# Two-branch sequence mixer, top-4 routed expert feed-forward and final normalisation

A Trainium2 kernel in raw Bass, and a series of changes to it. Each change is traced through the code, then its result is given.

The mixer runs three spans of 384 rows on five engines in raw blocks, with semaphores that SP clears at each span's end, and writes `h`, `xn` and router logits. Routing picks four experts per token, ranks the tokens with matmuls and scatters row ids into `table`. For each of 32 experts, `experts` runs a main block of 160 rows and a run-time number of 64-row tails: Pool gathers rows into `xg1` and `xg2`, PE transposes and multiplies, ACT and DVE evacuate PSUM and apply the gate, and Pool scatters the previous block's `yr1` and `yr2`. Cumulative counts such as `x_banks`, `act_made` and `y_rows`, scaled by the block number `blk`, order those engines. `combine` then sums the four expert rows per token through four buffer slots, normalises and stores.

## The inputs

The reference program's inputs, by name, type and shape:

~~~text
x: float32 [1, 1024, 1024]
meta_tokens: float32 [16, 1024]
hg_lb_logits: float32 [2, 512]
norm_mix: float32 [1, 1024]
w_in: float32 [1, 1024, 5128]
hg_norm: float32 [1, 512]
ml_conv_w: float32 [1, 4, 512]
ml_conv_b: float32 [1, 512]
ml_wq: float32 [1, 4, 128, 64]
ml_wk: float32 [1, 4, 128, 64]
ml_wv: float32 [1, 4, 128, 128]
ml_gate_b: float32 [1, 8]
ml_norm: float32 [1, 512]
ml_skip: float32 [1, 512]
w_branch_hg: float32 [1, 512, 1024]
w_branch_ml: float32 [1, 512, 1024]
w_out: float32 [1, 1024, 1024]
norm_ffn: float32 [1, 1024]
router_w: float32 [1, 1024, 32]
router_b: float32 [1, 32]
exp_w_gu: float32 [1, 32, 1024, 2048]
exp_b_gu: float32 [1, 32, 2048]
exp_w_down: float32 [1, 32, 1024, 1024]
exp_b_down: float32 [1, 32, 1024]
norm_final: float32 [1024]
~~~

## The kernel

This version passes the check below. Parts that the changes do not touch are left out, as marked.

~~~python
import numpy as np
import concourse.bass as bass
from concourse import mybir
from contextlib import ExitStack
F32 = mybir.dt.float32
I32 = mybir.dt.int32
U32 = mybir.dt.uint32
ALU = mybir.AluOpType
ACT = mybir.ActivationFunctionType
AX = mybir.AxisListType
P = 128
D = 1024
KD = D // P
META, SEQ = 16, 1024
CH = 128
NCH = 3
SPAN = NCH * CH
NSPAN = 3
ROWS = NSPAN * SPAN
LEAD = ROWS - SEQ
PAD = LEAD - META
H = 4
W = 512
QK = 64
SUB = 16
NSUB = CH // SUB
EPS = 1e-6
NEG = -1e30
BIG = 1e34
E = 32
TOPK = 4
FF = 1024
CAP = 1024
NT = SEQ // P
MAIN, TAIL = 160, 64
TAB = E * CAP + 256
LIMIT, ALPHA = 7.0, 1.702
NOROW = 1 << 20
WC = 256
NRING = 4
C_HQ, C_HF, C_HI, C_HG, C_MM, C_MO, C_IF, C_G0 = 0, 512, 1024, 1536, 2048, 2560, 3072, 3080
C_G1 = C_G0 + D
class Events:
    def __init__(self, nc, ctx):
        self.nc, self.ctx, self.made = nc, ctx, {}
    def __call__(self, name):
        if name not in self.made:
            self.made[name] = self.ctx.enter_context(self.nc.semaphore(name))
        return self.made[name]
class Banks:
    def __init__(self, nbanks):
        self.n, self.at, self.jobs, self.count, self.owner = nbanks, 0, {}, {"A": 0, "D": 0}, {}
        self.total = 0
    def add(self, name, engine, width=1):
        at = self.at if self.at + width <= self.n else 0
        before = [self.owner[b] for b in range(at, at + width) if b in self.owner]
        waits = {}
        for e, c in before:
            waits[e] = max(waits.get(e, 0), c)
        self.count[engine] += 1
        self.total += 1
        for b in range(at, at + width):
            self.owner[b] = (engine, self.count[engine])
        self.at = at + width
        self.jobs[name] = (at, self.total, waits, engine)
    def bank(self, name):
        return self.jobs[name][0]
# ... lines 68 to 135 left out
def build(nc, ins, out, dbg=None):
    with ExitStack() as top:
        ev = Events(nc, top)
        def dram(name, shape, dt=F32):
            return nc.dram_tensor(name, shape, dt, kind="ExternalOutput" if dbg else "Internal").ap()
        d = {
            "h": dram("h_rows", [ROWS, D]),
            "xn": dram("xn_rows", [ROWS, D]),
            "table": dram("row_table", [TAB, 2], I32),
            "y": dram("y_rows", [TOPK * SEQ, D]),
        }
        lg = top.enter_context(nc.sbuf_tensor("lg", [P, NSPAN * NCH, E], F32))
        ident = top.enter_context(nc.sbuf_tensor("ident", [P, P], F32))
# ... lines 149 to 151 left out
def mixer(nc, ins, d, lg, ident, ev):
    with ExitStack() as ctx:
        def sb(name, shape, dt=F32):
            return ctx.enter_context(nc.sbuf_tensor(name, shape, dt))
# ... lines 156 to 168 left out
        VA = P + 2
# ... lines 170 to 199 left out
        ps = ctx.enter_context(nc.psum_tensor("ps", [P, 8, 512], F32))
# ... lines 201 to 203 left out
        J = span_jobs()
        L = weight_chunks()
# ... lines 206 to 212 left out
        def bank(name, parts=P, w=512):
            return ps[0:parts, J.bank(name), 0:w]
# ... lines 215 to 217 left out
        SETUP = ("const", "smallw", "lbs")
# ... lines 219 to 235 left out
        ENGINES = 5
        def span_end(eng, s):
            eng.nop().then_inc(ev("span_ended"), 1)
            eng.wait_ge(ev("span_cleared"), s + 1)
            eng.nop()
        w_in = ins["w_in"].rearrange("l (k p) n -> p (l k) n", p=P)
        wbh = ins["w_branch_hg"].rearrange("l (k p) n -> p (l k) n", p=P)
        wbm = ins["w_branch_ml"].rearrange("l (k p) n -> p (l k) n", p=P)
        w_out = ins["w_out"].rearrange("l (k p) n -> p (l k) n", p=P)
        xin = ins["rows"].rearrange("(i p) n -> p i n", p=P)
        hrows = d["h"].rearrange("(i p) n -> p i n", p=P)
        nrows = d["xn"].rearrange("(i p) n -> p i n", p=P)
        block = ctx.enter_context(nc.Block())
        @block.gpsimd
        def _(pool):
            g = nc.gpsimd
            n = [0]
            def link(ins_):
                n[0] += 1
                ins_.then_inc(ev("pool_const"), 1)
                pool.wait_ge(ev("pool_const"), n[0])
            link(g.memset(ident[:], 0.0))
            link(g.affine_select(out=ident[:], in_=ident[:], compare_op=ALU.not_equal, fill=1.0, base=0,
                                 pattern=[[-1, P]], channel_multiplier=1))
            link(g.memset(mge[:], 0.0))
            link(g.affine_select(out=mge[:], in_=mge[:], compare_op=ALU.is_ge, fill=NEG, base=0,
                                 pattern=[[1, CH]], channel_multiplier=-1))
            link(g.memset(mask[:], 1))
            link(g.affine_select(out=mask[:], in_=mask[:], compare_op=ALU.is_ge, fill=0.0, base=0,
                                 pattern=[[1, CH]], channel_multiplier=-1))
            link(g.memset(keep[:], 1.0))
            link(g.memset(keep[:, 0:1], 0.0))
            link(g.memset(keep4[:], 1.0))
            for c in range(NCH):
                link(g.memset(keep4[:, c * CH:c * CH + 1], 0.0))
            link(g.memset(padneg[:], 0.0))
            link(g.memset(padneg[:, 0:PAD], NEG))
            link(g.memset(sel[:], 0.0))
            link(g.affine_select(out=sel[:], in_=sel[:], compare_op=ALU.not_equal, fill=-1.0, base=0,
                                 pattern=[[-1, H], [0, P]], channel_multiplier=1))
            link(g.memset(ones4[:], 1.0))
            link(g.memset(epsc[:], EPS))
            link(g.memset(sh[:], 0.0))
            link(g.memset(sm[:], 0.0))
            link(g.memset(mst[:], 0.0))
            link(g.memset(mmT[:], 0.0))
            link(g.memset(va[:], 1.0))
            g.memset(sct[:], 0.0).then_inc(ev("const"), 1)
            with pool.Fori(0, NSPAN) as s:
                pool.wait_ge(ev("ps_ready"), J.ready(("xT", KD - 1)))
                pool.wait_ge(ev("bh_ready"), 1)
                g.memset(region[:], 0.0).then_inc(ev("kdec_zero"), 1)
                pool.wait_ge(ev("kdec_zero"), 1)
                for c in range(NCH):
                    if c:
                        pool.wait_ge(ev("ps_ready"), J.ready(("sc", c - 1)))
                    for i in range(NSUB):
                        n_s = (i + 1) * SUB
                        ref = bh[:, :, c * CH + i * SUB + SUB // 2 - 1:c * CH + i * SUB + SUB // 2]
                        g.tensor_tensor(kdec[:, :, i, 0:n_s], ref.broadcast_to([P, H, n_s]),
                                        bh[:, :, c * CH:c * CH + n_s], ALU.subtract).then_inc(ev("kexp_arg"), 1)
                for m in range(8):
                    pool.wait_ge(ev("branches"), m + 1)
                    g.tensor_tensor(merged[:, m], merged[:, m], ml_gated(m), ALU.add).then_inc(ev("merged"), 1)
                span_end(pool, s)
        @block.vector
        def _(dve):
            v = nc.vector
            seq = [0]
            def link(ins_, *also):
# ... lines 306 to 308 left out
                for name in also:
                    dve.sem_inc(ev(name), 1)
            def freed(name):
                assert J.jobs[name][3] == "D"
                dve.sem_inc(ev("D_freed"), 1)
            def ready(name):
                dve.wait_ge(ev("ps_ready"), J.ready(name))
# ... lines 316 to 321 left out
            with dve.Fori(0, NSPAN) as s:
# ... lines 323 to 337 left out
                for j in range(H):
                    link(v.tensor_scalar(conv[:, j], mmT[:, j, 0:SPAN], cw[:, 0, j:j + 1], cb[:, j:j + 1],
                                         ALU.mult, ALU.add))
                    for w in range(1, 4):
                        link(v.scalar_tensor_tensor(conv[:, j], mmT[:, j, w:w + SPAN], cw[:, w, j:j + 1],
                                                    conv[:, j], ALU.mult, ALU.add))
                    dve.sem_inc(ev("conv_lin"), 1)
                for j in range(H):
                    dve.wait_ge(ev("hf_sig"), j + 1)
                    link(v.tensor_scalar(tmp1[:, j], tmp1[:, j], oml[:, j:j + 1], lb[:, j:j + 1], ALU.mult, ALU.add))
                dve.sem_inc(ev("f_ready"), 1)
                link(v.tensor_scalar(kh[:], tmp1, -1.0, 1.0, ALU.mult, ALU.add))
                for j in range(H):
# ... lines 351 to 385 left out
                for c in range(NCH):
                    cs = slice(c * CH, (c + 1) * CH)
                    end = slice((c + 1) * CH - 1, (c + 1) * CH)
                    link(v.tensor_tensor_scan(rm[:, cs], rc[:, cs], rc[:, cs], mst[:, c:c + 1], ALU.max, ALU.max))
                    link(v.tensor_tensor(mst[:, c + 1:c + 2], rb[:, end], rm[:, end], ALU.add))
                    link(v.tensor_scalar(mneg[:, c:c + 1], rm[:, end], -1.0, None, ALU.mult))
                link(v.tensor_tensor(rb[:], rb[:], rm[:], ALU.add), "rows")
                link(v.memset(padneg[:], 0.0))
                dve.wait_ge(ev("row_exps"), 1)
                for c in range(NCH):
                    end = slice((c + 1) * CH - 1, (c + 1) * CH)
                    link(v.tensor_scalar(dwp[:, c], ident[0:H, 0:H], ra[:, end], None, ALU.mult))
                dve.sem_inc(ev("dwp"), 1)
                for i in range(NCH):
                    ready(("vm", i))
# ... lines 401 to 410 left out
                for c in range(NCH):
                    cs = slice(c * CH, (c + 1) * CH)
                    for i in range(NSUB):
                        n_s = (i + 1) * SUB
                        dve.wait_ge(ev("kexp"), c * NSUB + i + 1)
                        link(v.scalar_tensor_tensor(kdec[:, :, i, 0:n_s], kdec[:, :, i, 0:n_s], BIG,
                                                    kh[:, :, c * CH:c * CH + n_s], ALU.min, ALU.mult))
                    dve.sem_inc(ev("kdec"), 1)
                    ready(("mb", c))
                    if c:
                        dve.wait_ge(ev("ps_ready"), J.ready(("intra", c - 1)))
                    for h in range(H):
                        link(v.scalar_tensor_tensor(wgt[:, h], bank(("mb", c)).rearrange("p (h t) -> p h t", h=H)[:, h],
                                                    cols[:, c, 0, h:h + 1], mge[:], ALU.add, ALU.min))
                    dve.sem_inc(ev("wexp_arg"), 1)
                    freed(("mb", c))
                    link(v.tensor_tensor(kw[:], kt[:, c], cols[:, c, 3].rearrange("p (h o) -> p h o", o=1)
# ... lines 428 to 438 left out
                    for h in range(H):
                        link(v.scalar_tensor_tensor(sh[:, h], sh[:, h], ebl[:, h, c:c + 1],
                                                    bank(("ds", c)).rearrange("p (h t) -> p h t", h=H)[:, h],
                                                    ALU.mult, ALU.add))
                    dve.sem_inc(ev("sh_new"), 1)
                    freed(("ds", c))
                    dve.wait_ge(ev("inter_sc"), c + 1)
# ... lines 446 to 451 left out
                    for h in range(H):
                        link(v.scalar_tensor_tensor(sm[:, h, 0:P + 1], sm[:, h, 0:P + 1], wpb[:, c, h:h + 1],
                                                    two(("dm", c), QK)[:, h // 2, h % 2], ALU.mult, ALU.add))
                    dve.sem_inc(ev("sm_new"), 1)
                    freed(("dm", c))
                    den = nd[:, :, P:P + 1].rearrange("p h o -> p (h o)")
                    link(v.scalar_tensor_tensor(hs[:, 0], den, -1.0, den, ALU.mult, ALU.max))
                    link(v.tensor_tensor(hs[:, 0], hs[:, 0], cols[:, c, 2], ALU.max))
                    link(v.reciprocal(hs[:, 0], hs[:, 0]))
                    if c:
# ... lines 462 to 495 left out
                for u in range(4):
                    for i in range(NCH):
# ... lines 498 to 500 left out
                        freed(("wo", u, i))
                dve.sem_inc(ev("h_ready"), 1)
                for i in range(NCH):
                    dve.wait_ge(ev("ss2"), i + 1)
# ... lines 505 to 514 left out
        def _(act):
            a = nc.scalar
            seq = [0]
            def link(ins_, *also):
# ... lines 519 to 521 left out
                for name in also:
                    act.sem_inc(ev(name), 1)
            def freed(name):
                assert J.jobs[name][3] == "A"
                act.sem_inc(ev("A_freed"), 1)
            def ready(name):
                act.wait_ge(ev("ps_ready"), J.ready(name))
            act.wait_ge(ev("lbd"), 1)
            a.activation(lb[:], lb[:], ACT.Sigmoid, scale=-1.0).then_inc(ev("lbs"), 1)
            with act.Fori(0, NSPAN) as s:
# ... lines 532 to 585 left out
                for i in range(NCH):
                    ready(("kt", i))
                    link(a.copy(kt[:, i].rearrange("p h d -> p (h d)"), bank(("kt", i), P, H * QK)), "kt")
                    freed(("kt", i))
                act.wait_ge(ev("rows"), 1)
                for c in range(NCH):
                    cs = slice(c * CH, (c + 1) * CH)
# ... lines 593 to 649 left out
        def _(pe):
# ... lines 651 to 661 left out
            with pe.Fori(0, NSPAN) as s:
# ... lines 663 to 674 left out
                def project(name, u, jobs, kt_, rhs):
                    weights(name, u)
                    for j in range(2):
# ... lines 678 to 681 left out
                        done(last)
                def rows(name, u, jobs, lhs):
                    weights(name, u)
                    for i in range(NCH):
# ... lines 686 to 690 left out
                for name in ("mm", "hf", "hi", "hq", "hg", "mo"):
                    for u in range(2):
                        if name == "hi":
                            rows(name, u, [("hi", u, i) for i in range(NCH)], xT)
                        else:
                            project(name, u, [(name, 2 * u + j) for j in range(2)], KD, xT)
# ... lines 697 to 801 left out
                for u in range(4):
                    rows("wo", u, [("wo", u, i) for i in range(NCH)], merged)
                pe.wait_ge(ev("xn_ready"), NCH)
                for k in range(KD):
# ... lines 806 to 818 left out
        def _(sp):
            for dst, src in small:
                sp.dma_start(dst, src, allow_slow_non_contiguous=True).then_inc(ev("smallw"), 16)
            setup = {"const", "smallw", "lbs", "lbd", "oml", "pool_const", "span_ended", "span_cleared", "span_clearing"}
            with sp.Fori(0, NSPAN) as s:
                sp.dma_start(xrow[:], xin[:, bass.ds(s * NCH, NCH), :]).then_inc(ev("x_loaded"), 16)
                for n, (name, u, c0) in enumerate(L):
                    src = {"b0": wbh, "b1": wbm, "wo": w_out}.get(name, w_in)
                    kt_ = H if name in ("b0", "b1") else KD
                    if n >= NRING:
                        sp.wait_ge(ev("ps_ready"), J.ready(last_use(*L[n - NRING][0:2])))
                    sp.dma_start(ring[:, n % NRING, 0:kt_, :], src[:, :, c0:c0 + WC]).then_inc(ev(f"w_loaded{n % NRING}"), 16)
                sp.wait_ge(ev("h_ready"), 1)
                sp.dma_start(hrows[:, bass.ds(s * NCH, NCH), :], xs).then_inc(ev("rows_stored"), 16)
                sp.wait_ge(ev("xn_ready"), NCH)
                sp.dma_start(nrows[:, bass.ds(s * NCH, NCH), :], xrow[:]).then_inc(ev("rows_stored"), 16)
                sp.wait_ge(ev("rows_stored"), 32)
                sp.nop().then_inc(ev("span_ended"), 1)
                sp.wait_ge(ev("span_ended"), ENGINES * (s + 1))
                sp.nop().then_inc(ev("span_clearing"), 1)
                for name in [m for m in ev.made if m not in setup]:
                    sp.sem_clear(ev(name))
                sp.nop().then_inc(ev("span_cleared"), 1)
def from_routing(nc, ins, d, lg, ident, ev, out):
    with ExitStack() as ctx:
        def sb(name, shape, dt=F32):
            return ctx.enter_context(nc.sbuf_tensor(name, shape, dt))
# ... lines 846 to 853 left out
def routing(nc, ins, d, lg, ident, ev, dest, gw, ntail, biasT, eps2):
    with ExitStack() as ctx:
        def sb(name, shape, dt=F32):
            return ctx.enter_context(nc.sbuf_tensor(name, shape, dt))
# ... lines 858 to 871 left out
        ps = ctx.enter_context(nc.psum_tensor("rps", [P, 4, 512], F32))
        block = ctx.enter_context(nc.Block())
        @block.sync
        def _(sp):
            sp.dma_start(bgu[:], ins["exp_b_gu"].rearrange("l e n -> (l e) n")).then_inc(ev("biases"), 16)
            sp.dma_start(bdn[:], ins["exp_b_down"].rearrange("l e n -> (l e) n")).then_inc(ev("biases"), 16)
            sp.wait_ge(ev("r_blank"), 2)
            sp.dma_start(d["table"].rearrange("(p n) o -> p (n o)", p=P),
                         blank[:].rearrange("p n o -> p (n o)")).then_inc(ev("table_blank"), 16)
        @block.gpsimd
        def _(pool):
            g = nc.gpsimd
            g.memset(blank[:, :, 0:1], 0).then_inc(ev("r_blank"), 1)
            g.memset(blank[:, :, 1:2], NOROW).then_inc(ev("r_blank"), 1)
            g.iota(iota_i[:], pattern=[[1, E]], base=0, channel_multiplier=0).then_inc(ev("r_iota"), 1)
            for k in range(TOPK):
                g.iota(rowid[:, k, :, 0:1], pattern=[[P, NT], [0, 1]], base=LEAD, channel_multiplier=1)\
                    .then_inc(ev("rowid"), 1)
                g.iota(rowid[:, k, :, 1:2], pattern=[[P, NT], [0, 1]], base=k * SEQ, channel_multiplier=1)\
                    .then_inc(ev("rowid"), 1)
            g.memset(eps2[:], EPS)
            g.memset(ones[:], 1.0).then_inc(ev("r_const"), 1)
            g.memset(tri[:], 1.0).then_inc(ev("r_const"), 1)
            pool.wait_ge(ev("r_const"), 2)
            g.affine_select(out=tri[:], in_=tri[:], compare_op=ALU.is_gt, fill=0.0, base=0,
                            pattern=[[1, P]], channel_multiplier=-1).then_inc(ev("r_const"), 1)
            pool.wait_ge(ev("table_blank"), 16)
            pool.wait_ge(ev("dest"), 1)
            pool.wait_ge(ev("rowid"), 2 * TOPK)
            for k in range(TOPK):
                for i in range(NT):
                    g.indirect_dma_start(out=d["table"], out_offset=bass.IndirectOffsetOnAxis(ap=dest[:, k, i:i + 1], axis=0),
                                         in_=rowid[:, k, i], in_offset=None).then_inc(ev("table"), 16)
            pool.wait_ge(ev("table"), 16 * TOPK * NT)
        @block.vector
        def _(dve):
            v = nc.vector
            n = [0]
            def link(ins_):
                n[0] += 1
                ins_.then_inc(ev("r_step"), 1)
                dve.wait_ge(ev("r_step"), n[0])
            for i in range(NT):
                link(v.max(top[:, i], lg[:, NSPAN * NCH - NT + i]))
                link(v.max_index(topi[:, i], top[:, i], lg[:, NSPAN * NCH - NT + i]))
            link(v.tensor_copy(topf[:], topi[:]))
            dve.wait_ge(ev("r_iota"), 1)
            link(v.tensor_copy(iota[:], iota_i[:]))
            link(v.tensor_scalar(ebase[:], iota[:], float(CAP), None, ALU.mult))
            every = iota[:].rearrange("p (o e) -> p o e", o=1).broadcast_to([P, NT, E])
            for k in range(TOPK):
                link(v.tensor_tensor(hot[:, k], every, topf[:, :, k:k + 1].broadcast_to([P, NT, E]), ALU.is_equal))
            link(v.tensor_tensor(chosen[:], hot[:, 0], hot[:, 1], ALU.add))
            for k in range(2, TOPK):
                link(v.tensor_tensor(chosen[:], chosen[:], hot[:, k], ALU.add))
            link(v.memset(before[:, 0], 0.0))
            for i in range(NT):
                link(v.tensor_tensor(before[:, i + 1], before[:, i], chosen[:, i], ALU.add))
            dve.sem_inc(ev("chosen"), 1)
            link(v.tensor_tensor(gw[:], top[:, :, 0:TOPK], top[:, :, 0:1].broadcast_to([P, NT, TOPK]), ALU.subtract))
            dve.sem_inc(ev("gw_arg"), 1)
            dve.wait_ge(ev("gw_exp"), 1)
            link(v.tensor_reduce(wsum[:].rearrange("p t o -> p (t o)"), gw[:], AX.X, ALU.add))
            link(v.reciprocal(wsum[:], wsum[:]))
            link(v.tensor_tensor(gw[:], gw[:], wsum[:].broadcast_to([P, NT, TOPK]), ALU.mult))
            dve.wait_ge(ev("ranks"), 1)
            rank = ps[:, 0, 0:NT * E].rearrange("p (t e) -> p t e", e=E)
            link(v.tensor_tensor(before[:, 0:NT], rank, ebase[:].rearrange("p (o e) -> p o e", o=1)
                                 .broadcast_to([P, NT, E]), ALU.add))
            for k in range(TOPK):
                link(v.tensor_tensor(prod[:], hot[:, k], before[:, 0:NT], ALU.mult))
                link(v.tensor_reduce(destf[:, k], prod[:], AX.X, ALU.add))
            link(v.tensor_copy(dest[:], destf[:]))
            dve.sem_inc(ev("dest"), 1)
            link(v.tensor_copy(cntf[:, 0], ps[0:1, 1, 0:E]))
            link(v.memset(cntf[:, 1], 0.0))
            for m in range(-(-(CAP - MAIN) // TAIL)):
                link(v.scalar_tensor_tensor(cntf[:, 1], cntf[:, 0], float(MAIN + m * TAIL), cntf[:, 1],
                                            ALU.is_gt, ALU.add))
            link(v.tensor_copy(ntail[:], cntf[:, 1]))
            dve.wait_ge(ev("bias_cols"), 1)
            link(v.tensor_copy(biasT[:, 0:12].rearrange("p a e -> p (a e)"), ps[:, 2, 0:12 * E]))
            link(v.tensor_copy(biasT[:, 12:24].rearrange("p a e -> p (a e)"), ps[:, 3, 0:12 * E]))
        @block.scalar
        def _(act):
            act.wait_ge(ev("gw_arg"), 1)
            nc.scalar.activation(gw[:], gw[:], ACT.Exp).then_inc(ev("gw_exp"), 1)
        @block.tensor
        def _(pe):
            t = nc.tensor
            pe.wait_ge(ev("biases"), 32)
            gu = bgu[:].rearrange("e (j p two) -> e two j p", two=2, p=P)
            for n in range(24):
                src = gu[:, n // 8, n % 8] if n < 16 else bdn[:, (n - 16) * P:(n - 15) * P]
                last = t.transpose(ps[:, 2 + n // 12, (n % 12) * E:(n % 12 + 1) * E], src, ident[0:E, 0:E])
            last.then_inc(ev("bias_cols"), 1)
            pe.wait_ge(ev("chosen"), 1)
            pe.wait_ge(ev("r_const"), 3)
            for i in range(NT):
                o = ps[:, 0, i * E:(i + 1) * E]
                t.matmul(o, tri[:], chosen[:, i], start=True, stop=False)
                t.matmul(o, ones[:], before[:, i], start=False, stop=True)
            t.matmul(ps[:, 1, 0:E], ones[:], before[:, NT], start=True, stop=True).then_inc(ev("ranks"), 1)
def experts(nc, ins, d, ident, ev, ntail, biasT):
    with ExitStack() as ctx:
        def sb(name, shape, dt=F32):
            return ctx.enter_context(nc.sbuf_tensor(name, shape, dt))
        NGP, NDP, PC = 4, 2, 512
        wgu = sb("wgu", [P, NGP, KD, PC])
        wdn = sb("wdn", [P, NDP, KD, PC])
        REST = MAIN - P
# ... lines 983 to 987 left out
        sg = sb("sg", [P, 2, MAIN])
        actT = sb("actT", [P, KD, MAIN])
        yT = sb("yT", [P, KD, MAIN])
        yr1, yr2 = sb("yr1", [P, D]), sb("yr2", [REST, D])
        bcol = sb("bcol", [P, 24])
        ps = ctx.enter_context(nc.psum_tensor("eps", [P, 8, 512], F32))
        BANKS = {"x": (0, 1), "gu": (2, 3, 4, 5), "dn": (6, 7), "yr": (1, 0)}
        PIECES = NGP + NDP
        def parts(n):
            return (P, n - P) if n > P else (n // 2, n // 2)
        def bank(kind, k):
            b = BANKS[kind]
            return b[k % len(b)]
        wgu_v = ins["exp_w_gu"].rearrange("l e (k p) n -> p (l e) k n", p=P)
        wdn_v = ins["exp_w_down"].rearrange("l e (k p) n -> p (l e) k n", p=P)
        def over_blocks(eng, name, body, each=None):
            reg = eng.alloc_register(name)
            eng.reg_mov(reg, 0)
            with eng.Fori(0, E) as e:
                if each:
                    each(e)
                more = eng.value_load(ntail[0:1, bass.ds(e, 1)], min_val=0, max_val=-(-(CAP - MAIN) // TAIL))
                with eng.If(more > 0):
                    with eng.Fori(0, more) as i:
                        body(e, TAIL, eng.snap(reg, min_val=0, max_val=512), e * CAP + MAIN + i * TAIL)
                        eng.reg_add(reg, reg, 1)
                with eng.Else():
                    eng.nop()
                body(e, MAIN, eng.snap(reg, min_val=0, max_val=512), e * CAP)
                eng.reg_add(reg, reg, 1)
            return eng.snap(reg, min_val=0, max_val=512)
        block = ctx.enter_context(nc.Block())
        @block.sync
        def _(sp):
            sp.nop().then_inc(ev("pieces_free"), PIECES)
            with sp.Fori(0, E) as e:
                for p in range(PIECES):
                    sp.wait_ge(ev("pieces_free"), e * PIECES + p + 1)
                    if p < NGP:
                        dst, src = wgu[:, p], wgu_v[:, bass.ds(e, 1), :, p * PC:(p + 1) * PC]
                    else:
                        q = p - NGP
                        dst, src = wdn[:, q], wdn_v[:, bass.ds(e, 1), :, q * PC:(q + 1) * PC]
                    sp.nop()
                    sp.dma_start(dst, src.rearrange("p o k n -> p (o k) n")).then_inc(ev(f"piece{p}"), 16)
        @block.gpsimd
        def _(pool):
            g = nc.gpsimd
            def store_rows():
                for src, to in ((yr1, to1), (yr2, to2)):
                    g.indirect_dma_start(out=d["y"], out_offset=bass.IndirectOffsetOnAxis(ap=to[:], axis=0),
                                         in_=src[:], in_offset=None, bounds_check=TOPK * SEQ - 1,
                                         oob_is_err=False).then_inc(ev("y_stored"), 16)
            def body(e, n, blk, row0):
                n1, n2 = parts(n)
                pool.wait_ge(ev("rows"), blk * 32)
                pool.nop().then_inc(ev("pool_turn"), 1)
                g.dma_start(ids1[0:n1], d["table"][bass.ds(row0, n1), :]).then_inc(ev("ids"), 16)
                g.dma_start(ids2[0:n2], d["table"][bass.ds(row0 + n1, n2), :]).then_inc(ev("ids"), 16)
                pool.wait_ge(ev("ids"), blk * 32 + 32)
                pool.wait_ge(ev("x_banks"), blk * 3)
                pool.nop().then_inc(ev("pool_turn"), 1)
                for xg, ids, m in ((xg1, ids1, n1), (xg2, ids2, n2)):
                    g.indirect_dma_start(out=xg[0:m], out_offset=None, in_=d["xn"],
                                         in_offset=bass.IndirectOffsetOnAxis(ap=ids[0:m, 0:1], axis=0))\
                        .then_inc(ev("rows"), 16)
                pool.wait_ge(ev("y_rows"), blk * 4)
                pool.nop().then_inc(ev("pool_turn"), 1)
                store_rows()
                pool.wait_ge(ev("y_stored"), blk * 32 + 32)
                pool.nop().then_inc(ev("pool_turn"), 1)
                for to, ids, m, whole in ((to1, ids1, n1, P), (to2, ids2, n2, REST)):
                    if m < whole:
                        g.memset(to[:], NOROW).then_inc(ev("to_cleared"), 1)
                        g.drain()
                    g.tensor_copy(to[0:m], ids[0:m, 1:2]).then_inc(ev("to_set"), 1)
                pool.wait_ge(ev("to_set"), blk * 2 + 4)
                pool.nop().then_inc(ev("pool_turn"), 1)
            for buf, value in ((to1, NOROW), (to2, NOROW)):
                g.memset(buf[:], value).then_inc(ev("to_set"), 1)
            for buf in (yr1, yr2):
                g.memset(buf[:], 0.0).then_inc(ev("yr_blank"), 1)
            pool.wait_ge(ev("to_set"), 2)
            pool.wait_ge(ev("yr_blank"), 2)
            total = over_blocks(pool, "pool_blk", body)
            pool.wait_ge(ev("y_rows"), total * 4)
            pool.nop().then_inc(ev("pool_turn"), 1)
            store_rows()
            pool.wait_ge(ev("y_stored"), total * 32 + 32)
            pool.nop().then_inc(ev("pool_turn"), 1)
        @block.tensor
        def _(pe):
            t = nc.tensor
            def body(e, n, blk, row0):
                n1, n2 = parts(n)
                def piece_done(name, value):
                    if n == MAIN:
                        pe.wait_ge(ev(name), value)
                        pe.sem_inc(ev("pieces_free"), 1)
                pe.wait_ge(ev("rows"), blk * 32 + 32)
                for m in range(3):
                    if m == 0:
                        pe.wait_ge(ev("y_rows"), blk * 4)
                        pe.nop().then_inc(ev("pe_turn"), 1)
                    if m == 2:
                        pe.wait_ge(ev("xT_made"), blk * 3 + 1)
                        pe.nop().then_inc(ev("pe_turn"), 1)
                    for k in range(3 * m, min(3 * m + 3, KD)):
                        o = ps[:, bank("x", m), (k % 3) * MAIN:(k % 3) * MAIN + n]
                        t.transpose(o[:, 0:n1], xg1[0:n1, k * P:(k + 1) * P], ident[0:n1, 0:n1])
                        last = t.transpose(o[:, n1:n], xg2[0:n2, k * P:(k + 1) * P], ident[0:n2, 0:n2])
                    last.then_inc(ev("x_banks"), 1)
                for jj in range(8):
                    if jj == 0:
                        pe.wait_ge(ev("xT_made"), blk * 3 + 3)
                    pe.wait_ge(ev("gu_read"), blk * 8 + jj + 1)
                    if jj % 2 == 0:
                        pe.wait_ge(ev(f"piece{jj // 2}"), e * 16 + 16)
                    for two in range(2):
                        o = ps[:, bank("gu", jj), two * 256:two * 256 + n]
                        for k in range(KD):
                            c = (jj % 2) * 256 + two
                            last = t.matmul(o, wgu[:, jj // 2, k, c:c + 255:2], xT[:, k, 0:n],
                                            start=k == 0, stop=k == KD - 1)
                    last.then_inc(ev("gu_banks"), 1)
                    if jj and jj % 2 == 0:
                        piece_done("gu_banks", blk * 8 + jj)
                for m in range(3):
                    if m == 0:
                        pe.wait_ge(ev("act_made"), blk * 8 + 8)
                    if m == 2:
                        pe.wait_ge(ev("yT_made"), blk * 3 + 1)
                    for j in range(3 * m, min(3 * m + 3, KD)):
                        if j % 4 == 0:
                            pe.wait_ge(ev(f"piece{NGP + j // 4}"), e * 16 + 16)
                        o = ps[:, bank("dn", m), (j % 3) * MAIN:(j % 3) * MAIN + n]
                        for k in range(KD):
                            last = t.matmul(o, wdn[:, j // 4, k, (j % 4) * P:(j % 4 + 1) * P], actT[:, k, 0:n],
                                            start=k == 0, stop=k == KD - 1)
                    last.then_inc(ev("dn_banks"), 1)
                    if m == 0:
                        piece_done("gu_banks", blk * 8 + 8)
                for q in range(4):
                    half, rest = q % 2, q // 2
                    if q == 0:
                        pe.wait_ge(ev("yT_made"), blk * 3 + 2)
                    if q == 1:
                        pe.wait_ge(ev("yT_made"), blk * 3 + 3)
                    if q >= 2:
                        pe.wait_ge(ev("y_rows"), blk * 4 + q - 1)
                    pe.nop().then_inc(ev("pe_turn"), 1)
                    a, z = (0, n1) if rest == 0 else (n1, n)
                    for j in range(4):
                        last = t.transpose(ps[0:z - a, bank("yr", q), j * P:(j + 1) * P],
                                           yT[:, half * 4 + j, a:z], ident[:])
                    last.then_inc(ev("yr_banks"), 1)
                    if q == 0:
                        piece_done("dn_banks", blk * 3 + 2)
                        piece_done("dn_banks", blk * 3 + 3)
            over_blocks(pe, "pe_blk", body)
        @block.vector
        def _(dve):
            v = nc.vector
            def each(e):
                v.tensor_copy(bcol[:], biasT[:, :, bass.ds(e, 1)].rearrange("p a o -> p (a o)")).then_inc(ev("bcol"), 1)
                dve.wait_ge(ev("bcol"), e + 1)
                dve.nop()
            def body(e, n, blk, row0):
                n1, n2 = parts(n)
                def finish(jj):
                    s = jj % 2
                    dve.wait_ge(ev("sg_made"), blk * 8 + jj + 1)
                    v.tensor_tensor(actT[:, jj, 0:n], ut[:, s, 0:n], sg[:, s, 0:n], ALU.mult).then_inc(ev("act_made"), 1)
                for jj in range(8):
                    s = jj % 2
                    dve.wait_ge(ev("gu_banks"), blk * 8 + jj + 1)
                    if jj != 1:
                        dve.wait_ge(ev("act_made"), blk * 8 + max(jj - 1, 0))
                    b = ps[:, bank("gu", jj)]
                    v.tensor_scalar(gt[:, s, 0:n], b[:, 0:n], bcol[:, jj:jj + 1], LIMIT, ALU.add, ALU.min)\
                        .then_inc(ev("g_made"), 1)
                    v.tensor_scalar(ut[:, s, 0:n], b[:, 256:256 + n], bcol[:, 8 + jj:9 + jj], LIMIT, ALU.add, ALU.min)\
                        .then_inc(ev("gu_read"), 1)
                    dve.wait_ge(ev("gu_read"), blk * 8 + jj + 1 + 4)
                    v.tensor_scalar(ut[:, s, 0:n], ut[:, s, 0:n], -LIMIT, 1.0, ALU.max, ALU.add)\
                        .then_inc(ev("u_made"), 1)
                    dve.wait_ge(ev("u_made"), blk * 8 + jj + 1)
                    v.tensor_tensor(ut[:, s, 0:n], ut[:, s, 0:n], gt[:, s, 0:n], ALU.mult).then_inc(ev("ug_made"), 1)
                    dve.wait_ge(ev("ug_made"), blk * 8 + jj + 1)
                    if jj:
                        finish(jj - 1)
                finish(7)
                for q in range(4):
                    half, rest = q % 2, q // 2
                    dve.wait_ge(ev("yr_banks"), blk * 4 + q + 1)
                    if q == 0:
                        dve.wait_ge(ev("y_stored"), blk * 32 + 32)
                    dst = (yr1, yr2)[rest]
                    m = (n1, n2)[rest]
                    v.tensor_copy(dst[0:m, half * 512:(half + 1) * 512], ps[0:m, bank("yr", q)]).then_inc(ev("y_rows"), 1)
            dve.nop().then_inc(ev("gu_read"), 4)
            over_blocks(dve, "dve_blk", body, each)
        @block.scalar
        def _(act):
            a = nc.scalar
            def body(e, n, blk, row0):
                n1, n2 = parts(n)
                for m in range(3):
                    act.wait_ge(ev("x_banks"), blk * 3 + m + 1)
                    w = min(3, KD - 3 * m)
                    src = ps[:, bank("x", m), 0:w * MAIN].rearrange("p (k n) -> p k n", k=w)[:, :, 0:n]
                    a.copy(xT[:, 3 * m:3 * m + w, 0:n], src).then_inc(ev("xT_made"), 1)
                for jj in range(8):
                    s = jj % 2
                    act.wait_ge(ev("g_made"), blk * 8 + jj + 1)
                    if jj >= 2:
                        act.wait_ge(ev("act_made"), blk * 8 + jj - 1)
                    a.activation(sg[:, s, 0:n], gt[:, s, 0:n], ACT.Sigmoid, scale=ALPHA).then_inc(ev("sg_made"), 1)
                for m in range(3):
                    act.wait_ge(ev("dn_banks"), blk * 3 + m + 1)
                    for j in range(3 * m, min(3 * m + 3, KD)):
                        last = a.activation(yT[:, j, 0:n], ps[:, bank("dn", m), (j % 3) * MAIN:(j % 3) * MAIN + n],
                                            ACT.Identity, bias=bcol[:, 16 + j:17 + j])
                    last.then_inc(ev("yT_made"), 1)
            over_blocks(act, "act_blk", body)
def combine(nc, ins, d, ev, dest, gw, eps2, out):
    with ExitStack() as ctx:
        def sb(name, shape, dt=F32):
            return ctx.enter_context(nc.sbuf_tensor(name, shape, dt))
        NBUF = 4
        yg = sb("yg", [P, NBUF, TOPK, D])
        acc = sb("acc", [P, NBUF, D])
        sq = sb("sq", [P, D])
        nfin = sb("nfin", [P, D])
        s2 = sb("s2", [P, NT, 2])
        block = ctx.enter_context(nc.Block())
        hrows = d["h"][LEAD:ROWS].rearrange("(i p) n -> i p n", p=P)
        yrows = d["y"].rearrange("(k i p) n -> i p k n", k=TOPK, p=P)
        orows = out.rearrange("(i p) n -> i p n", p=P)
        @block.sync
        def _(sp):
            sp.dma_start(nfin[:], ins["norm_final"].rearrange("(o n) -> o n", o=1).broadcast_to([P, D])).then_inc(ev("nfin"), 16)
            for i in range(NT):
                if i >= NBUF:
                    sp.wait_ge(ev("out_stored"), 16 * (i - NBUF + 1))
                sp.dma_start(acc[:, i % NBUF], hrows[i]).then_inc(ev(f"hl{i % NBUF}"), 16)
                sp.dma_start(yg[:, i % NBUF], yrows[i]).then_inc(ev(f"yg{i % NBUF}"), 16)
                if i >= 1:
                    sp.wait_ge(ev("final"), i)
                    sp.dma_start(orows[i - 1], acc[:, (i - 1) % NBUF]).then_inc(ev("out_stored"), 16)
            sp.wait_ge(ev("final"), NT)
            sp.dma_start(orows[NT - 1], acc[:, (NT - 1) % NBUF]).then_inc(ev("out_stored"), 16)
            sp.wait_ge(ev("out_stored"), 16 * NT)
        @block.vector
        def _(dve):
            v = nc.vector
            n = [0]
            def link(ins_):
                n[0] += 1
                ins_.then_inc(ev("c_step"), 1)
                dve.wait_ge(ev("c_step"), n[0])
            dve.wait_ge(ev("nfin"), 16)
            for i in range(NT):
                b = i % NBUF
                dve.wait_ge(ev(f"hl{b}"), 16 * (i // NBUF + 1))
                dve.wait_ge(ev(f"yg{b}"), 16 * (i // NBUF + 1))
                for k in range(TOPK):
                    link(v.scalar_tensor_tensor(acc[:, b], yg[:, b, k], gw[:, i, k:k + 1], acc[:, b], ALU.mult, ALU.add))
                dve.sem_inc(ev("summed"), 1)
                dve.wait_ge(ev("c_rms"), i + 1)
                link(v.reciprocal(s2[:, i, 1:2], s2[:, i, 0:1]))
                link(v.scalar_tensor_tensor(acc[:, b], acc[:, b], s2[:, i, 1:2], nfin[:], ALU.mult, ALU.mult))
                dve.sem_inc(ev("final"), 1)
        @block.scalar
        def _(act):
            a = nc.scalar
            for i in range(NT):
                act.wait_ge(ev("summed"), i + 1)
                a.activation(sq[:], acc[:, i % NBUF], ACT.Square, accum_out=s2[:, i, 0:1]).then_inc(ev("c_sq"), 1)
                act.wait_ge(ev("c_sq"), i + 1)
                a.activation(s2[:, i, 0:1], s2[:, i, 0:1], ACT.Sqrt, scale=1.0 / D, bias=eps2[:, 0:1]).then_inc(ev("c_rms"), 1)
_SMALL = ["hg_lb_logits", "norm_mix", "w_in", "hg_norm", "ml_conv_w", "ml_conv_b", "ml_wq", "ml_wk", "ml_wv",
          "ml_gate_b", "ml_norm", "ml_skip", "w_branch_hg", "w_branch_ml", "w_out", "norm_ffn", "router_w",
          "router_b", "exp_w_gu", "exp_b_gu", "exp_w_down", "exp_b_down", "norm_final"]
def kernel(**inputs):
    import concourse.bacc as bacc
    from concourse.bass_utils import run_bass_kernel_spmd
    nc = bacc.Bacc("TRN2", target_bir_lowering=False, num_devices=1)
    arrays = {n: np.ascontiguousarray(inputs[n]) for n in _SMALL}
    x, meta = np.asarray(inputs["x"]), np.asarray(inputs["meta_tokens"])
    arrays["rows"] = np.concatenate([np.zeros((PAD, D), x.dtype), meta, x[0]], axis=0)
    ins = {n: nc.dram_tensor(n, a.shape, mybir.dt.from_np(a.dtype), kind="ExternalInput").ap() for n, a in arrays.items()}
    out = nc.dram_tensor("out", [SEQ, D], F32, kind="ExternalOutput").ap()
    build(nc, ins, out)
    r = run_bass_kernel_spmd(nc, [arrays], core_ids=[0])
    return r.results[0]["out"].reshape(1, SEQ, D)
~~~

## The check

Each version is built for the chip and then run in the instruction-level simulator with its race detector on. The run must end, and the outputs must be finite and agree with the reference within bounds. A version can fail by a data race (a PSUM bank conflict among them), a semaphore race, a deadlock, NaN or inf, wrong values, a read of memory that it has not written, or a refusal by the build. The simulator fills memory that was never written with NaN and refuses most reads of bytes that still belong to an earlier tile.

## Change 1, to the kernel above

~~~diff
--- before.py
+++ after.py
@@ -1229,15 +1229,16 @@
             sp.dma_start(nfin[:], ins["norm_final"].rearrange("(o n) -> o n", o=1).broadcast_to([P, D])).then_inc(ev("nfin"), 16)
             for i in range(NT):
                 if i >= NBUF:
-                    sp.wait_ge(ev("out_stored"), 16 * (i - NBUF + 1))
+                    sp.wait_ge(ev(f"out_stored{i % NBUF}"), 16 * (i // NBUF))
                 sp.dma_start(acc[:, i % NBUF], hrows[i]).then_inc(ev(f"hl{i % NBUF}"), 16)
                 sp.dma_start(yg[:, i % NBUF], yrows[i]).then_inc(ev(f"yg{i % NBUF}"), 16)
                 if i >= 1:
                     sp.wait_ge(ev("final"), i)
-                    sp.dma_start(orows[i - 1], acc[:, (i - 1) % NBUF]).then_inc(ev("out_stored"), 16)
+                    sp.dma_start(orows[i - 1], acc[:, (i - 1) % NBUF]).then_inc(ev(f"out_stored{(i - 1) % NBUF}"), 16)
             sp.wait_ge(ev("final"), NT)
-            sp.dma_start(orows[NT - 1], acc[:, (NT - 1) % NBUF]).then_inc(ev("out_stored"), 16)
-            sp.wait_ge(ev("out_stored"), 16 * NT)
+            sp.dma_start(orows[NT - 1], acc[:, (NT - 1) % NBUF]).then_inc(ev(f"out_stored{(NT - 1) % NBUF}"), 16)
+            for b in range(NBUF):
+                sp.wait_ge(ev(f"out_stored{b}"), 16 * (NT // NBUF))
         @block.vector
         def _(dve):
             v = nc.vector
~~~

In `combine`, the single semaphore `out_stored` for the output stores becomes one semaphore per buffer slot, with the reuse wait and the closing waits recounted. Two things are to be checked: whether `16 * (i // NBUF)` on the slot's semaphore covers the store of tile `i - NBUF` before `acc` is reloaded, and whether the closing waits cover all `NT` stores.

With `NT` 8 and `NBUF` 4, the reuse wait runs for `i` from 4 to 7 and asks `out_stored{i % NBUF}` for 16. The store of tile `i - 4` adds its 16 to that same slot and was issued in iteration `i - 3`, so the wait can be met. The slot's next store, of tile `i`, is issued only after this wait, so a count of 16 belongs to one store alone. The Trainium skill (DMA: Bandwidth & Descriptors) asks for one semaphore per in-flight slot and counts only the full 16 as landed. The store has therefore read `acc` before the reload. It was itself issued after `final` reached `i - 3`, when DVE had finished with that slot of `yg` as well.

Stores 0 to 6 are issued in the loop and store 7 after it. Slot `b` receives tiles `b` and `b + 4`, two stores and 32 counts. The four closing waits ask for `16 * (NT // NBUF)`, which is 32 each, so 4 times 2 covers all eight stores.

Verdict: it passes the check.

Result: the version passed the check.

## Change 2, on top of change 1

~~~diff
--- before.py
+++ after.py
@@ -1040,18 +1040,16 @@
                                          oob_is_err=False).then_inc(ev("y_stored"), 16)
             def body(e, n, blk, row0):
                 n1, n2 = parts(n)
-                pool.wait_ge(ev("rows"), blk * 32)
-                pool.nop().then_inc(ev("pool_turn"), 1)
                 g.dma_start(ids1[0:n1], d["table"][bass.ds(row0, n1), :]).then_inc(ev("ids"), 16)
                 g.dma_start(ids2[0:n2], d["table"][bass.ds(row0 + n1, n2), :]).then_inc(ev("ids"), 16)
                 pool.wait_ge(ev("ids"), blk * 32 + 32)
-                pool.wait_ge(ev("x_banks"), blk * 3)
+                pool.wait_ge(ev("x_banks"), blk * 3 + 3)
                 pool.nop().then_inc(ev("pool_turn"), 1)
                 for xg, ids, m in ((xg1, ids1, n1), (xg2, ids2, n2)):
                     g.indirect_dma_start(out=xg[0:m], out_offset=None, in_=d["xn"],
                                          in_offset=bass.IndirectOffsetOnAxis(ap=ids[0:m, 0:1], axis=0))\
-                        .then_inc(ev("rows"), 16)
-                pool.wait_ge(ev("y_rows"), blk * 4)
+                        .then_inc(ev("gathered"), 16)
+                pool.wait_ge(ev("y_rows"), blk * 4 + 4)
                 pool.nop().then_inc(ev("pool_turn"), 1)
                 store_rows()
                 pool.wait_ge(ev("y_stored"), blk * 32 + 32)
@@ -1062,6 +1060,7 @@
                         g.drain()
                     g.tensor_copy(to[0:m], ids[0:m, 1:2]).then_inc(ev("to_set"), 1)
                 pool.wait_ge(ev("to_set"), blk * 2 + 4)
+                pool.wait_ge(ev("gathered"), blk * 32 + 32)
                 pool.nop().then_inc(ev("pool_turn"), 1)
             for buf, value in ((to1, NOROW), (to2, NOROW)):
                 g.memset(buf[:], value).then_inc(ev("to_set"), 1)
@@ -1070,7 +1069,7 @@
             pool.wait_ge(ev("to_set"), 2)
             pool.wait_ge(ev("yr_blank"), 2)
             total = over_blocks(pool, "pool_blk", body)
-            pool.wait_ge(ev("y_rows"), total * 4)
+            pool.wait_ge(ev("y_rows"), total * 4 + 4)
             pool.nop().then_inc(ev("pool_turn"), 1)
             store_rows()
             pool.wait_ge(ev("y_stored"), total * 32 + 32)
@@ -1084,10 +1083,10 @@
                     if n == MAIN:
                         pe.wait_ge(ev(name), value)
                         pe.sem_inc(ev("pieces_free"), 1)
-                pe.wait_ge(ev("rows"), blk * 32 + 32)
+                pe.wait_ge(ev("gathered"), blk * 32 + 32)
                 for m in range(3):
                     if m == 0:
-                        pe.wait_ge(ev("y_rows"), blk * 4)
+                        pe.wait_ge(ev("y_rows"), blk * 4 + 4)
                         pe.nop().then_inc(ev("pe_turn"), 1)
                     if m == 2:
                         pe.wait_ge(ev("xT_made"), blk * 3 + 1)
@@ -1114,7 +1113,7 @@
                         piece_done("gu_banks", blk * 8 + jj)
                 for m in range(3):
                     if m == 0:
-                        pe.wait_ge(ev("act_made"), blk * 8 + 8)
+                        pe.wait_ge(ev("act_made"), blk * 8 + 16)
                     if m == 2:
                         pe.wait_ge(ev("yT_made"), blk * 3 + 1)
                     for j in range(3 * m, min(3 * m + 3, KD)):
@@ -1134,7 +1133,7 @@
                     if q == 1:
                         pe.wait_ge(ev("yT_made"), blk * 3 + 3)
                     if q >= 2:
-                        pe.wait_ge(ev("y_rows"), blk * 4 + q - 1)
+                        pe.wait_ge(ev("y_rows"), blk * 4 + q - 1 + 4)
                     pe.nop().then_inc(ev("pe_turn"), 1)
                     a, z = (0, n1) if rest == 0 else (n1, n)
                     for j in range(4):
@@ -1144,6 +1143,7 @@
                     if q == 0:
                         piece_done("dn_banks", blk * 3 + 2)
                         piece_done("dn_banks", blk * 3 + 3)
+            pe.sem_inc(ev("x_banks"), 3)
             over_blocks(pe, "pe_blk", body)
         @block.vector
         def _(dve):
@@ -1162,7 +1162,7 @@
                     s = jj % 2
                     dve.wait_ge(ev("gu_banks"), blk * 8 + jj + 1)
                     if jj != 1:
-                        dve.wait_ge(ev("act_made"), blk * 8 + max(jj - 1, 0))
+                        dve.wait_ge(ev("act_made"), blk * 8 + max(jj - 1, 0) + 8)
                     b = ps[:, bank("gu", jj)]
                     v.tensor_scalar(gt[:, s, 0:n], b[:, 0:n], bcol[:, jj:jj + 1], LIMIT, ALU.add, ALU.min)\
                         .then_inc(ev("g_made"), 1)
@@ -1185,6 +1185,8 @@
                     dst = (yr1, yr2)[rest]
                     m = (n1, n2)[rest]
                     v.tensor_copy(dst[0:m, half * 512:(half + 1) * 512], ps[0:m, bank("yr", q)]).then_inc(ev("y_rows"), 1)
+            dve.sem_inc(ev("y_rows"), 4)
+            dve.sem_inc(ev("act_made"), 8)
             dve.nop().then_inc(ev("gu_read"), 4)
             over_blocks(dve, "dve_blk", body, each)
         @block.scalar
@@ -1193,7 +1195,7 @@
             def body(e, n, blk, row0):
                 n1, n2 = parts(n)
                 for m in range(3):
-                    act.wait_ge(ev("x_banks"), blk * 3 + m + 1)
+                    act.wait_ge(ev("x_banks"), blk * 3 + m + 1 + 3)
                     w = min(3, KD - 3 * m)
                     src = ps[:, bank("x", m), 0:w * MAIN].rearrange("p (k n) -> p k n", k=w)[:, :, 0:n]
                     a.copy(xT[:, 3 * m:3 * m + w, 0:n], src).then_inc(ev("xT_made"), 1)
@@ -1201,7 +1203,7 @@
                     s = jj % 2
                     act.wait_ge(ev("g_made"), blk * 8 + jj + 1)
                     if jj >= 2:
-                        act.wait_ge(ev("act_made"), blk * 8 + jj - 1)
+                        act.wait_ge(ev("act_made"), blk * 8 + jj - 1 + 8)
                     a.activation(sg[:, s, 0:n], gt[:, s, 0:n], ACT.Sigmoid, scale=ALPHA).then_inc(ev("sg_made"), 1)
                 for m in range(3):
                     act.wait_ge(ev("dn_banks"), blk * 3 + m + 1)
~~~

The gathers now count on `gathered`, awaited at the end of the Pool body instead of `rows` at its start, and `x_banks`, `y_rows` and `act_made` start at 3, 4 and 8. Two things are to be checked: whether every wait on those three semaphores carries the matching offset, and whether the gathers finish reading `ids1` and `ids2` before the next block's loads.

`x_banks` starts at 3 and gains 3 per block; its waits are Pool's `blk * 3 + 3` and ACT's `blk * 3 + m + 1 + 3`. `y_rows` starts at 4 and gains 4; Pool waits for `blk * 4 + 4` and `total * 4 + 4`, PE for `blk * 4 + 4` and `blk * 4 + q - 1 + 4`. `act_made` starts at 8 and gains 8; PE waits for `blk * 8 + 16`, ACT for `blk * 8 + jj - 1 + 8`, DVE for `blk * 8 + max(jj - 1, 0) + 8`. In all nine the head start cancels, so each asks for the same work as in the version it starts from. PE and DVE add the head starts before their loops, so block 0 is not held.

Each block's two gathers add 32 to `gathered`, and Pool's body ends by waiting for `blk * 32 + 32`, the full count of every gather issued. Full counts mean landed rows, so the offsets in `ids1` and `ids2` have been read before the next loads. Once issued, the gathers wait for no engine, so this wait clears. PE's first wait uses the same count.

Verdict: it passes the check.

Result: the version passed the check.

## Change 3, to the kernel above

~~~diff
--- before.py
+++ after.py
@@ -1144,6 +1144,7 @@
                     if q == 0:
                         piece_done("dn_banks", blk * 3 + 2)
                         piece_done("dn_banks", blk * 3 + 3)
+            pe.sem_inc(ev("x_banks"), 3)
             over_blocks(pe, "pe_blk", body)
         @block.vector
         def _(dve):
@@ -1162,7 +1163,7 @@
                     s = jj % 2
                     dve.wait_ge(ev("gu_banks"), blk * 8 + jj + 1)
                     if jj != 1:
-                        dve.wait_ge(ev("act_made"), blk * 8 + max(jj - 1, 0))
+                        dve.wait_ge(ev("act_made"), blk * 8 + max(jj - 1, 0) + 8)
                     b = ps[:, bank("gu", jj)]
                     v.tensor_scalar(gt[:, s, 0:n], b[:, 0:n], bcol[:, jj:jj + 1], LIMIT, ALU.add, ALU.min)\
                         .then_inc(ev("g_made"), 1)
~~~

The tensor engine adds 3 to `x_banks` before its block loop, and the vector engine's wait on `act_made` ahead of each gate and up step but that of `jj` 1 rises by 8. Two things are to be checked: whether the Pool and scalar waits on `x_banks` still imply that the transposes they guard are done, and whether `act_made` can reach the raised count.

Pool's wait asks `x_banks` for `blk * 3` and ACT's for `blk * 3 + m + 1`, both unchanged, while PE now adds 3 before any transpose. In block 1 Pool's count of 3 is met by the head start, so its gathers may overwrite `xg1` and `xg2` early. In block 0 ACT asks for 1, 2 and 3, and all three are met at once. PE's first transposes still wait for `rows` at 32, which takes Pool's id loads and then its gathers. ACT's `a.copy` therefore reads banks 0 and 1 of `eps` before PE has written them. `eps` and the mixer's `ps` each fill all eight banks, so those bytes still belong to an earlier tensor and the read is refused.

DVE's raised wait is a second fault. At `jj` 0 it asks `act_made` for 8, but only DVE's own later `finish` calls add to it. DVE gets there after `gu_banks`, whose matmuls wait for `xT_made` at 3, that is, for ACT's three copies. The bad read therefore comes first.

Verdict: it reads memory that it has not written, or goes out of bounds.

Result: the version read memory that it had not written, or went out of bounds.

~~~text
RuntimeError: Attempt to read data for psum tensor eps (id: 3) accessed memory that's potentially conflicting with
  - ps (line 200, 
~~~
